# A change to a kernel

A Trainium2 kernel in raw Bass. Each change is traced through the code before it is run; then its result is given, and at the end why.

## The inputs

From the reference program:

~~~python
D_MODEL = 1024
BATCH = 1
SEQ = 256
DEPTH = 2
BRANCH_WIDTH = 512
N_BRANCHES = 3
SWA_Q_HEADS = 8
SWA_KV_HEADS = 2
SWA_GROUP = SWA_Q_HEADS // SWA_KV_HEADS
SWA_HEAD_DIM = BRANCH_WIDTH // SWA_Q_HEADS
WINDOW = 128
N_BUCKETS = 32
MAX_DISTANCE = 128
CONV_CHANNELS = BRANCH_WIDTH
CONV_WIDTH = 31
MLA_HEADS = 8
MLA_Q_RANK = 256
MLA_KV_RANK = 128
MLA_NOPE_DIM = 64
MLA_ROPE_DIM = 32
MLA_V_DIM = BRANCH_WIDTH // MLA_HEADS
ROPE_THETA = 10000.0
Q_BLOCK = 128
D_FF = 4 * D_MODEL
EPS = 1e-6
NEG_INF = -1e30
IN_SPLIT_SIZES = (
    SWA_Q_HEADS * SWA_HEAD_DIM,
    SWA_KV_HEADS * SWA_HEAD_DIM,
    SWA_KV_HEADS * SWA_HEAD_DIM,
    2 * CONV_CHANNELS,
    MLA_Q_RANK,
    MLA_KV_RANK,
    MLA_ROPE_DIM,
    N_BRANCHES * D_MODEL,
)
IN_COLS = sum(IN_SPLIT_SIZES)
IN_SPLIT_POINTS = tuple(sum(IN_SPLIT_SIZES[: i + 1]) for i in range(len(IN_SPLIT_SIZES) - 1))
DEPTH_2 = 1
GRID_W = 64
CTX_LEN = 256
H_RET = 4
RET_DK = 128
RET_DV = 128
RET_W = H_RET * RET_DV
def setup_inputs(seed=0):
    out = dict(first_inputs(seed))
    for name, value in second_inputs(seed + 1).items():
        if name != "x":
            out[name + "_2"] = value
    return out
def setup_inputs(seed=0):
    import zlib
    import numpy as np
    out = dict(_drawn_inputs(seed))
    spreads = {}
    factors = {'swa_sinks': 5.902,
     'g_q_norm': 4.025,
     'g_kv_norm': 3.303,
     'b_conv_ln': 3.579,
     'norm_mix_post_2': 4.203,
     'norm_ffn_post_2': 6.246,
     'gdn_a_log_2': 2.812,
     'ret_gn_w_2': 4.008,
     'gdn_norm_w_2': 4.677}
    for name, (base, spread) in spreads.items():
        noise = np.random.default_rng([zlib.crc32(name.encode()), seed]).standard_normal(out[name].shape)
        drawn = base * np.exp(spread * noise) if base else spread * noise
        out[name] = jnp.asarray(drawn.astype(out[name].dtype))
    for name, factor in factors.items():
        out[name] = (out[name] * factor).astype(out[name].dtype)
    return out
~~~

## The kernel

This version passes the check below. Parts that the changes do not touch are left out, as marked.

~~~python
from contextlib import ExitStack
import numpy as np
import concourse.bass as bass
import concourse.mybir as mybir
ALU = mybir.AluOpType
ACT = mybir.ActivationFunctionType
AX = mybir.AxisListType
F32 = mybir.dt.float32
I32 = mybir.dt.int32
F32R = mybir.dt.float32r
P = 128
D = 1024
# ... lines 13 to 27 left out
RH = 4
C = 128
EXPERTS = 64
# ... lines 31 to 56 left out
    return [groups[size].pop(0) for size in UNIT_SIZES]
ORDER_OF_UNITS = unit_order()
assert sorted(ORDER_OF_UNITS) == list(range(UNITS)) and UNITS % 2 == 0
def entries():
    out = [(-1, "main", EXPERTS)]
    for i, u in enumerate(ORDER_OF_UNITS):
        for r in unit_experts(u):
            out.append((i, "spare" if u >= MAIN_UNITS else "main", r))
    return out
ENTRIES = entries()
LP = {}
_at = 0
for _name, _n in (("g_mix", 8), ("g_mlp", 8), ("g_q", 2), ("g_kv", 1), ("w_dw", 4 * CONV_W), ("b_dw", 4),
                  ("g_ln", 4), ("b_ln", 4), ("sinks", 8)):
    LP[_name] = _at
    _at += _n
LP_COLS = _at
VP = {}
_at = 0
for _name, _n in (("g_final", 8), ("rel_bias", 256), ("c", 8), ("c_ctx", 8), ("b_mod", 48), ("mix_pre", 8),
                  ("mix_post", 8), ("ffn_pre", 8), ("ffn_post", 8), ("gdn_conv", 36), ("ret_gn", 4),
                  ("gdn_norm", 4), ("ret_decay", 8), ("a_log", 8), ("dt_bias", 8), ("router_bias", 64)):
    VP[_name] = _at
    _at += _n
VP_COLS = _at
CP = {}
# ... lines 83 to 89 stand in the diff
CP_COLS = _at
CP_FIRST = CP["dist"]
ARENA = 28160
def tables():
    t = np.zeros((P, CP_COLS), np.float32)
    def put(name, a):
        t[:a.shape[0], CP[name]:CP[name] + a.shape[1]] = a
    i = np.arange(P)
    put("ident", np.eye(P, dtype=np.float32))
    le = i[None, :] <= i[:, None]
    put("causal", np.where(np.concatenate([le, np.ones_like(le), le], 1), 0.0, NEG))
    put("band", np.where(np.concatenate([le, ~le, le], 1), 0.0, NEG))
    half = N_BUCKETS // 2
    thr = [b if b <= half else int(np.ceil(half * (128 / half) ** ((b - half) / half) - 1e-9))
           for b in range(N_BUCKETS)]
    put("thr", np.tile(np.array(thr, np.float32), (P, 1)))
    freq = np.exp(np.float32(-np.log(10000.0)) * np.arange(16, dtype=np.float32) / np.float32(16)).astype(np.float32)
    t[64:96, CP["rope_freq"]] = np.concatenate([freq, freq])
    t[64:96, CP["rope_sign"]] = np.repeat([-1.0, 1.0], 16)
    put("dist", (i[None, :] - i[:, None]).astype(np.float32))
    put("tri_f", (i[:, None] <= i[None, :]).astype(np.float32))
    put("tri_b", (i[:, None] >= i[None, :]).astype(np.float32))
    put("strict_f", (i[:, None] < i[None, :]).astype(np.float32))
    put("strict_b", (i[:, None] > i[None, :]).astype(np.float32))
    lf, lb = [], []
    for n in range(7):
        b = 1 << n
        pair = (i[:, None] // (2 * b)) == (i[None, :] // (2 * b))
# ... lines 118 to 125 stand in the diff
    inv = (np.float32(10000.0) ** (-np.arange(32, dtype=np.float32) / np.float32(32))).astype(np.float32)
    ang = np.concatenate([(n // 64)[:, None].astype(np.float32) * inv, (n % 64)[:, None].astype(np.float32) * inv], 1)
    put("cos2", np.cos(ang).astype(np.float32).reshape(2, P, 64).transpose(1, 0, 2).reshape(P, 128))
    put("sin2", np.sin(ang).astype(np.float32).reshape(2, P, 64).transpose(1, 0, 2).reshape(P, 128))
    return t
PAIRS = (["x_norm", "q0", "q1", "kv", "cq", "ckv"] + [f"u{i}" for i in range(4)] + ["c_norm"]
         + [f"qup{i}" for i in range(4)] + [f"kup{i}" for i in range(4)] + ["vup0", "vup1"]
         + [f"gate{i}" for i in range(12)][:10] + ["conv_mean", "gate10", "conv_var", "gate11"]
         + [f"branch{i}" for i in range(12)] + [f"out{i}" for i in range(4)] + ["mlp_norm"]
         + [f"up{i}" for i in range(16)] + [f"down{i}" for i in range(4)])
PAIR_AT = {name: n for n, name in enumerate(PAIRS)}
assert len(PAIRS) % 2 == 0
BANK_PAIRS = len(PAIRS) // 2
def at(l, per_layer, n):
    return l * per_layer + n
def build(nc, stream, experts, params_once, params_layer, consts, positions, ctx_t, x_t, small, wt_rows, out):
    with ExitStack() as ctx:
        def sb(name, shape, dt=F32):
            return ctx.enter_context(nc.sbuf_tensor(name, shape, dt))
        def sem(name):
            return ctx.enter_context(nc.semaphore(name))
        ps = ctx.enter_context(nc.psum_tensor("ps", [P, 8, 512], F32))
        mem_at = -(-nc.sbuf_base // 32) * 32
        mem = sb("mem", [P, SLOTS * CHUNK + ARENA])
        arena = mem[:, SLOTS * CHUNK:]
        def placed(name, at_, dims, dt=F32R):
# ... lines 152 to 159 left out
        def carve(at_, *dims):
            n = int(np.prod(dims))
            v = arena[:, at_:at_ + n]
            if len(dims) == 1:
                return v
            names = "abc"[:len(dims)]
            return v.rearrange(f"p ({' '.join(names)}) -> p {' '.join(names)}", **dict(zip(names, dims)))
# ... lines 167 to 301 left out
        MOD_FIRST = 4
# ... lines 303 to 308 left out
        near = carve(2048, 2 * C // 8, C)
        far = carve(10752, 2 * C // 8, 2 * C)
        bias_rows = nc.dram_tensor("bias_rows", (C, HEADS, 384), F32, kind="Internal").ap()
# ... lines 312 to 340 left out
                        sp.dma_start(dst, src.rearrange("p (q k) -> p q k", q=2)).then_inc(s_bs, 16)
        def load_bias(sp):
            sp.wait_ge(s_bs, 16 * 6 * QG)
            sp.dma_start(bias[:, :, :], bias_rows).then_inc(s_bl, 16)
        c2 = carve(0, CP_COLS - CP_FIRST)
        hT = carve(2820, KT, 2 * T)
        vr = carve(6916, 4, RH, C)
        qr = carve(8964, 2, RH, C)
        qrT = carve(9988, RH, T)
        krT = carve(11012, RH, T)
        gpre = carve(12036, 8, 2, T + 2)
        gqpre = carve(12036 + 8 * 2 * (T + 2), 4, T + 2)
        gvT = carve(17196, RH, 2 * T)
        gkT = carve(19244, RH, 2 * T)
        gqT = carve(21292, RH, T)
        gkt = carve(22316, 4, RH, C)
        gvt = carve(24364, 4, RH, C)
        w_small = carve(26412, 640)
        sm = carve(27052, 1100)
        ctxT = bias[:, :, :].rearrange("p h k -> p (h k)")[:, 0:KT * T].rearrange("p (k t) -> p k t", k=KT)
        sq_x = carve(23552, KT, T)
        sq2 = carve(12036, KT, 2 * T)
        bflat = bias[:, :, :].rearrange("p h k -> p (h k)")
        kr = bflat[:, 0:2048].rearrange("p (t h d) -> p t h d", t=4, h=RH)
        o_ret = bflat[:, 2048:3072].rearrange("p (t h d) -> p t h d", t=2, h=RH)
        o_gdn = qr
# ... lines 367 to 372 stand in the diff
        r_qs = [carve(14596, RH, T), carve(15620, RH, T)]
        r_dm = carve(16644, RH, C)
        r_tmp = hT[:, 0:4, 0:C]
        rgT = carve(6916, 4, T)
        gzT = carve(7940, 4, T)
        gates_early = carve(9988, 4, T)
        gates_late = carve(22316, 12, T)
        sq_post = carve(22316, KT, T)
        def gates2(a, n):
            return gates_early[:, a:a + n, :] if a < 4 else gates_late[:, a - 4:a - 4 + n, :]
        EARLY = [("rg", n) for n in range(4)] + [("gz", n) for n in range(4)] + [("ga", n) for n in range(4)]
        def early_home(n):
            nm, k = EARLY[n]
            return {"rg": rgT, "gz": gzT, "ga": gates_early}[nm][:, k, :]
        ryT = carve(12036, 4, T)
        gyT = carve(13060, 4, T)
        merged2 = carve(14084, KT, T)
        mo = carve(16132, KT, T)
        oh = carve(18180, 2, RH, C)
        stat3 = carve(8964, 2 * T)
        h2T = carve(2820, KT, T)
        gu_at = [0, CHUNK, 2 * CHUNK, SLOTS * CHUNK + 4872, SLOTS * CHUNK + 8968]
        dn_at = [SLOTS * CHUNK + 13064 + 2048 * n for n in range(5)] + [SLOTS * CHUNK + 384]
        gu = [placed(f"expert_in_{n}", gu_at[n], [CHUNK], F32) for n in range(IN_RING)]
        dn = [placed(f"expert_out_{n}", dn_at[n], [2048], F32) for n in range(OUT_RING)]
        xg = [mem[:, 3 * CHUNK + 2048 * n:3 * CHUNK + 2048 * (n + 1)].rearrange("p (k s) -> p k s", k=KT) for n in range(2)]
# ... lines 399 to 438 left out
        def C2(name, n=C, start=0):
# ... lines 440 to 442 left out
        beta = sm[:, 32:64].rearrange("p (t c) -> p t c", t=4)
# ... lines 444 to 451 left out
        cdec = sm[:, 200:208]
        gmix = sm[:, 208:224].rearrange("p (s k) -> p s k", s=2)
        gpost = sm[:, 224:232]
        gffn = sm[:, 232:240]
        gpost2 = sm[:, 240:248]
        r8 = sm[:, 248:256]
        r8b = sm[:, 256:264]
        ab = sm[:, 264:328].rearrange("p (t c) -> p t c", t=4)
        be = [sm[:, 328 + 4 * d:332 + 4 * d] for d in range(2)]
        ksc = sm[:, 336:340]
        tmp_b = sm[:, 340:372].rearrange("p (t c) -> p t c", t=4)
        STEPS = [(q, s) for q in range(2) for s in range(2)]
        def tile_of(q, s, d):
            return 2 * q + (s if d == 0 else 1 - s)
        RET_STEPS = [(q, s, d) for q, s in STEPS[:3] for d in range(2)]
        F2 = ["fin", "cnorm", "m0", "xnorm"] + [f"m{i}" for i in range(1, MOD_FIRST)] + ["mt0"] + [f"rk{t}" for t in range(4)]
        F2 += ["m4", "rq2", "rq3"] + [f"gk{h}" for h in range(4)] + ["m5", "gqA", "gqB", "m6"] + [f"gv{h}" for h in range(4)] + ["m7", "gab"]
        F2 += [f"l2k{h}" for h in range(4)] + ["rv0", "rv1", "l2qA", "l2qB", "rv2", "rv3", "mt1", "m8", "krT2", "krT3", "qrT2", "qrT3", "m9"]
        F2 += [f"gkt{t}" for t in range(4)] + ["m10", "rkv000", "rkv001", "gvt0", "gvt1", "m11", "rkv010", "rkv011", "gvt2", "gvt3", "mt2"]
        F2 += ["gcol", "rkv100", "rkv101", "oret2", "oret3"]
        for q, s in STEPS:
            for d in range(2):
                F2 += [f"Gr{q}{s}{d}"]
            for d in range(2):
                F2 += [f"KK{q}{s}{d}", f"Br{q}{s}{d}"]
            if q:
# ... lines 478 to 489 stand in the diff
            F2 += [f"S{q}{s}{d}" for d in range(2)] + [f"early{3 * i + 2}"]
        F2 += [f"ga{i}" for i in range(2, 6)] + ["ryT0", "ryT1", "gyT0", "gyT1", "ga6", "ga7"]
        F2 += [f"wr{i}" for i in range(4)] + [f"wg{i}" for i in range(4)] + [f"wo{i}" for i in range(4)] + ["mnorm", "fnorm"]
        F2_AT = {name: n for n, name in enumerate(F2)}
        assert len(F2_AT) == len(F2)
        full2 = [sem(f"result_full_{b}") for b in range(8)]
        free2 = [sem(f"result_free_{b}") for b in range(8)]
        events = {name: sem(name) for name in (
            "squares", "modulated", "unit_squares", "heads_ready",
            "decay_ready", "ret_keys_scaled", "ret_scores", "ret_scores_decayed",
            "spread", "level_mask", "inverse", "u_copied", "rhs", "w_copied", "spread_q", "vnew", "queries", "tail", "heads_normed", "branch_inputs", "merged2",
            "tables_full", "turned", "gathered", "gate_up_done", "hidden_turned", "down_done",
            "combined", "h2_rounded", "silu_done", "gathered_copied", "hidden_copied", "y_by_scalar",
            "h2_rest", "routing", "expert_hidden_ready", "picks_ready", "gives_ready", "y_by_vector",
            "scalar_step_2", "loads2",
            "mean_squares", "roots", "x_steps", "normed", "copied", "pads_clear", "conv_inputs",
            "convs", "decay_exps",
            "ret_exps", "exponents",
            "last", "relative", "decays",
            "gq_exp", "gates_ready_2",
            "router_exp",
            "mod_rows", "mod_turned", "x_out", "vector_step_2",
        )}
        in_landed = {"main": landed + [sem("expert_in_landed")], "spare": [sem(f"spare_in_landed_{n}") for n in range(IN_RING)]}
        out_landed = {kind: [sem(f"{kind}_out_landed_{n}") for n in range(OUT_RING)] for kind in ("main", "spare")}
        in_count, out_count, gate_up_at, down_at = [], [], [1, 2], [1]
# ... lines 516 to 538 left out
        def E_(name):
            return events[name]
        def b2(name):
            return F2_AT[name] % 8
        def bank2(name, *dims):
            v = ps[:, b2(name), :]
            return v if not dims else v.rearrange("p (a b) -> p a b", a=dims[0])
# ... lines 546 to 548 left out
        def got(eng, name):
            eng.wait_ge(full2[b2(name)], F2_AT[name] // 8 + 1)
        def read(eng, name):
            eng.sem_inc(free2[b2(name)], 1)
        def over(a, shape):
            return a.broadcast_to(shape)
        def heads_col(a, n=C):
            return a.rearrange("p (h o) -> p h o", o=1).broadcast_to([P, a.shape[1], n])
        def heads_row(a, h=RH):
            return a.rearrange("p (o n) -> p o n", o=1).broadcast_to([P, h, a.shape[1]])
        def second_tensor(pe):
# ... lines 560 to 648 left out
            def keys_values(n):
# ... lines 650 to 653 left out
                for h in range(4):
                    mm = nc.tensor.matmul(bank2(name)[:, h * P:(h + 1) * P], r_ks[n % 2][:, h, :], vr[:, tile_of(q, s, d), h, :], start=True, stop=True)
# ... lines 656 to 674 left out
            unit_sums([f"l2k{h}" for h in range(4)], gkt, 1)
            w = take()
            token_tiles("rv", w, (0, 1))
            unit_sums(["l2qA", "l2qB"], gvt, 5)
# ... lines 679 to 689 left out
            for t in range(4):
                turned(f"gkt{t}", lambda h: gkT[:, h, t * P:(t + 1) * P])
# ... lines 692 to 695 left out
            for t in (0, 1):
                turned(f"gvt{t}", lambda h: gvT[:, h, t * P:(t + 1) * P])
# ... lines 698 to 700 left out
            for t in (2, 3):
                turned(f"gvt{t}", lambda h: gvT[:, h, t * P:(t + 1) * P])
# ... lines 703 to 726 left out
            def heads4(name, lhs, rhs, more=None):
                room(pe, name)
                for h in range(4):
                    y = bank2(name)[:, h * P:(h + 1) * P]
                    mm = nc.tensor.matmul(y, lhs(h), rhs(h), start=True, stop=more is None)
                    if more is not None:
                        mm = nc.tensor.matmul(y, more[0](h), more[1](h), start=False, stop=True)
                done(mm, name)
            early_chunk = [None]
            def early(n):
                if n % 4 == 0:
                    early_chunk[0] = take()
                name = f"early{n}"
                room(pe, name)
                for k in range(KT):
                    a = ((n % 4) * KT + k) * P
                    mm = mul(bank2(name)[:, 0:T], early_chunk[0][:, a:a + P], xh(k), k == 0, k == KT - 1)
                done(mm, name)
                if n % 4 == 3:
                    spent()
            for i, (q, s) in enumerate(STEPS):
                def keys(d):
                    t = tile_of(q, s, d)
                    return lambda h: gkT[:, h, t * P:(t + 1) * P]
                for d in range(2):
                    pe.wait_ge(E_("spread"), 4 * i + d + 1)
                    heads4(f"Gr{q}{s}{d}", lambda h: buf[d][U][:, h, :], lambda h: C2("tri_f" if d == 0 else "tri_b"))
                for d in range(2):
                    heads4(f"KK{q}{s}{d}", keys(d), keys(d))
                    pe.wait_ge(E_("spread"), 4 * i + d + 3)
                    heads4(f"Br{q}{s}{d}", lambda h: buf[d][X][:, h, :], lambda h: T_("ident", P))
                if q:
                    for d in range(2):
# ... lines 760 to 780 stand in the diff
                    heads4(f"w{q}{s}{d}", lambda h: B[X][:, h, :], lambda h: B[XT][:, h, :])
                for d in range(2):
                    B = buf[d]
                    pe.wait_ge(E_("w_copied"), 2 * i + d + 1)
                    heads4(f"v{q}{s}{d}", lambda h: B[XT][:, h, :], lambda h: B[AT][:, h, :],
                           (lambda h: B[U][:, h, :], lambda h: state[d][:, h, :]))
                if q:
                    for d in range(2):
                        B = buf[d]
                        pe.wait_ge(E_("spread_q"), 2 * s + d + 1)
                        heads4(f"Gq{q}{s}{d}", lambda h: B[XT][:, h, :], lambda h: C2("tri_f" if d == 0 else "tri_b"))
                    for d in range(2):
                        B = buf[d]
                        pe.wait_ge(E_("vnew"), 2 * i + d + 1)
                        pe.wait_ge(E_("queries"), 2 * s + d + 1)
                        heads4(f"o{q}{s}{d}", lambda h: B[PT][:, h, :], lambda h: B[MT][:, h, :],
                               (lambda h: B[AT][:, h, :], lambda h: state[d][:, h, :]))
                for d in range(2):
                    B = buf[d]
                    pe.wait_ge(E_("vnew"), 2 * i + d + 1)
                    pe.wait_ge(E_("tail"), 2 * i + d + 1)
                    heads4(f"S{q}{s}{d}", lambda h: B[X][:, h, :], lambda h: B[MT][:, h, :])
                early(3 * i + 2)
            for i in range(1, 3):
                features([f"ga{2 * i}", f"ga{2 * i + 1}"], take(), xh, KT)
                spent()
# ... lines 807 to 831 left out
            for b in range(8):
                pe.wait_ge(free2[b], (len(F2) - b + 7) // 8)
# ... lines 834 to 989 left out
        def second_scalar(act):
# ... lines 991 to 999 left out
            def copy_mod(i):
# ... lines 1001 to 1005 left out
                read(act, f"m{i}")
# ... lines 1007 to 1024 left out
            for c in range(8):
                lg = V_("ret_decay", c)
                A(kdec[:, c:c + 1], C2("col", 1, 1 if c < 4 else 0), ACT.Exp, scale=lg)
                z = A(cdec[:, c:c + 1], lg, ACT.Exp, scale=float(C))
            z.then_inc(E_("ret_exps"), 1)
            for t in range(4):
                got(act, f"rk{t}")
                link(A(kr[:, t, :, :].rearrange("p h d -> p (h d)"), bank2(f"rk{t}"), ACT.Copy, scale=float(C ** -0.5)))
                read(act, f"rk{t}")
            act.sem_inc(E_("copied"), 1)
            copy_mod(4)
            for t in (2, 3):
                got(act, f"rq{t}")
                link(nc.scalar.copy(qr[:, t - 2, :, :].rearrange("p h d -> p (h d)"), bank2(f"rq{t}")))
                read(act, f"rq{t}")
# ... lines 1040 to 1044 left out
            def conv_read(name, n):
                act.wait_ge(E_("conv_inputs"), n)
                read(act, name)
# ... lines 1048 to 1055 left out
            for h in range(4):
                act.wait_ge(E_("convs"), h + 1)
                link(A(gkT[:, h, :], gkT[:, h, :], ACT.Silu))
                A(gkt[:, h, :, :].rearrange("p h d -> p (h d)"), gkT[:, h, :], ACT.Square).then_inc(E_("unit_squares"), 1)
# ... lines 1060 to 1062 left out
            for i in range(2):
                act.wait_ge(E_("convs"), 2 * i + 6)
                link(A(gqT[:, 2 * i:2 * i + 2, :], gqT[:, 2 * i:2 * i + 2, :], ACT.Silu))
                A(gvt[:, i, :, :].rearrange("p (a h) d -> p a (h d)", a=2), gqT[:, 2 * i:2 * i + 2, :], ACT.Square).then_inc(E_("unit_squares"), 1)
# ... lines 1067 to 1069 left out
            read(act, "gab")
            act.sem_inc(E_("copied"), 1)
            def copy_values(t):
                got(act, f"rv{t}")
                link(nc.scalar.copy(vr[:, t, :, :].rearrange("p h d -> p (h d)"), bank2(f"rv{t}")))
                read(act, f"rv{t}")
# ... lines 1076 to 1092 left out
            A(beta, ab[:, :, 8:16], ACT.Exp, scale=-1.0)
# ... lines 1094 to 1097 left out
            for t in (2, 3):
                got(act, f"krT{t}")
                link(nc.scalar.copy(krT[:, :, (t - 2) * P:(t - 1) * P], bank2(f"krT{t}", 4)))
                read(act, f"krT{t}")
            for t in (2, 3):
                got(act, f"qrT{t}")
                link(nc.scalar.copy(qrT[:, :, (t - 2) * P:(t - 1) * P], bank2(f"qrT{t}", 4)))
                read(act, f"qrT{t}")
            act.sem_inc(E_("copied"), 1)
            copy_mod(9)
            for t in range(4):
                got(act, f"gkt{t}")
                link(nc.scalar.copy(gkt[:, t, :, :], bank2(f"gkt{t}", 4)))
                read(act, f"gkt{t}")
# ... lines 1112 to 1118 left out
            def copy_turned_values(t):
                got(act, f"gvt{t}")
                link(nc.scalar.copy(gvt[:, t, :, :], bank2(f"gvt{t}", 4)))
                read(act, f"gvt{t}")
            copy_turned_values(0)
            copy_turned_values(1)
            copy_mod(11)
            act.wait_ge(E_("exponents"), 2)
            for d in range(2):
                for h in range(4):
                    z = A((r_dm if d == 0 else r_tmp)[:, h, :], distm[d], ACT.Exp, scale=V_("ret_decay", 4 * d + h))
            z.then_inc(E_("ret_exps"), 1)
            copy_turned_values(2)
            copy_turned_values(3)
            act.sem_inc(E_("copied"), 1)
            act.wait_ge(E_("decay_ready"), 3)
            link(A(egcol, gcol, ACT.Exp))
            act.sem_inc(E_("decay_exps"), 1)
            def copy_early(n):
                got(act, f"early{n}")
                link(nc.scalar.copy(early_home(n), bank2(f"early{n}")[:, 0:T]))
                read(act, f"early{n}")
            for i, (q, s) in enumerate(STEPS):
                for d in range(2):
                    g = f"{q}{s}{d}"
                    B = buf[d]
                    act.wait_ge(E_("last"), 2 * i + d + 1)
                    A(eglast[d], glast[d], ACT.Exp)
                    link(A(etail[d], etail[d], ACT.Exp))
                    act.wait_ge(E_("relative"), 2 * i + d + 1)
                    link(A(B[PT], B[PT], ACT.Exp))
# ... lines 1150 to 1156 stand in the diff
                        read(act, f"U{n}_{q}{s}{d}")
                        act.sem_inc(E_("u_copied"), 1)
                for d in range(2):
                    got(act, f"w{q}{s}{d}")
                    link(A(buf[d][U], bank2(f"w{q}{s}{d}", 4), ACT.Copy, scale=-1.0))
                    read(act, f"w{q}{s}{d}")
                    act.sem_inc(E_("w_copied"), 1)
                for d in range(2):
                    got(act, f"v{q}{s}{d}")
                    link(nc.scalar.copy(buf[d][MT], bank2(f"v{q}{s}{d}", 4)))
                    read(act, f"v{q}{s}{d}")
                    act.sem_inc(E_("vnew"), 1)
                if q:
                    for d in range(2):
                        got(act, f"Gq{q}{s}{d}")
                        link(A(buf[d][AT], bank2(f"Gq{q}{s}{d}", 4), ACT.Exp))
                        read(act, f"Gq{q}{s}{d}")
                        act.sem_inc(E_("gq_exp"), 1)
                copy_early(3 * i + 2)
            link(A(gates_early, gates_early, ACT.Tanh, scale=0.5))
            for i in range(2, 4):
                got(act, f"ga{i}")
                link(A(gates2(2 * i, 2), bank2(f"ga{i}", 2), ACT.Tanh, scale=0.5))
                read(act, f"ga{i}")
            for n in range(2):
                act.wait_ge(E_("mean_squares"), n + 10)
# ... lines 1183 to 1186 left out
            for i in range(4, 8):
                got(act, f"ga{i}")
                link(A(gates2(2 * i, 2), bank2(f"ga{i}", 2), ACT.Tanh, scale=0.5))
                read(act, f"ga{i}")
# ... lines 1191 to 1255 left out
        l2 = [a.rearrange("p h d -> p (h d)") for a in [gkt[:, h, :, :] for h in range(4)] + [gvt[:, h, :, :] for h in range(2)]]
        rowb = [carve(27432 + 128 * n, C) for n in range(2)]
        distm = [carve(27688 + 128 * n, C) for n in range(2)]
        def sync_tail(sp):
# ... lines 1260 to 1264 left out
            for n, (i, kind, r) in enumerate(ENTRIES):
                if n == 0 or kind != "main":
                    continue
# ... lines 1268 to 1276 left out
        def spare_loads(pool):
# ... lines 1278 to 1283 left out
            for n, (i, kind, r) in enumerate(ENTRIES):
                if kind != "spare":
                    continue
# ... lines 1287 to 1291 left out
        def second_vector(dve):
# ... lines 1293 to 1299 left out
            read(dve, "fin")
# ... lines 1301 to 1307 left out
            def add_mod(name, first, last, scales):
# ... lines 1309 to 1313 left out
                read(dve, name)
                for n in scales:
                    link(ts(modT[:, 8 * n:8 * n + 8, :], modT[:, 8 * n:8 * n + 8, :], 1.0, None, ALU.add))
            for name, o, n in (("cnorm", T, 2), ("xnorm", 0, 3)):
# ... lines 1318 to 1320 left out
                read(dve, name)
# ... lines 1322 to 1347 left out
            s1, s2 = (carve(27432 + 256 * n, RH, C // 2) for n in range(2))
            for t in range(2):
                cos = heads_row(C2("cos2", 64, 64 * t))
                sin = heads_row(C2("sin2", 64, 64 * t))
                for a in (kr[:, 2 + t, :, :], qr[:, t, :, :]):
# ... lines 1353 to 1357 left out
                    tt(a1, a1, s2, ALU.subtract)
                    link(tt(a2, a2, s1, ALU.add))
            dve.sem_inc(E_("heads_ready"), 1)
            ts(rowb[0], C2("row"), 1.0, None, ALU.add)
            link(ts(rowb[1], C2("row"), -1.0, float(C), ALU.mult, ALU.add))
# ... lines 1363 to 1366 left out
            def scale_keys(n):
# ... lines 1368 to 1371 left out
                tt(r_ks[n % 2], kr[:, tile_of(q, s, d), :, :], heads_col(kdec[:, 4 * d:4 * d + 4]), ALU.mult).then_inc(E_("ret_keys_scaled"), 1)
# ... lines 1373 to 1381 left out
            def unit_root(h):
# ... lines 1383 to 1385 left out
                read(dve, name)
# ... lines 1387 to 1398 left out
            for h in range(6):
# ... lines 1400 to 1402 left out
                else:
                    a = gqT[:, 2 * (h - 4):2 * (h - 4) + 2, :]
                    z = stt(a, l2[h].rearrange("p (a t) -> p a t", a=2), float(C ** -0.5), a, ALU.mult, ALU.mult)
# ... lines 1406 to 1417 left out
            link(ts(beta, beta, 1.0, None, ALU.add))
            link(nc.vector.reciprocal(beta, beta))
            dve.sem_inc(E_("decay_ready"), 1)
            prev = [None, None]
            for n, (q, s, d) in enumerate(RET_STEPS):
                if n == 4:
# ... lines 1424 to 1429 left out
                    read(dve, "gcol")
# ... lines 1431 to 1442 left out
                read(dve, name)
# ... lines 1444 to 1455 left out
            for t in (2, 3):
# ... lines 1457 to 1462 left out
                read(dve, name)
# ... lines 1464 to 1467 left out
            for i, (q, s) in enumerate(STEPS):
                for d in range(2):
                    t = tile_of(q, s, d)
                    e = slice(4 * d, 4 * d + 4)
                    cp(buf[d][U], heads_col(la[:, t, e])).then_inc(E_("spread"), 1)
                for d in range(2):
                    t = tile_of(q, s, d)
                    e = slice(4 * d, 4 * d + 4)
                    cp(buf[d][X], heads_col(beta[:, t, e])).then_inc(E_("spread"), 1)
                    tt(be[d], beta[:, t, e], egcol[:, t, e], ALU.mult)
                for d in range(2):
                    t = tile_of(q, s, d)
                    e = slice(4 * d, 4 * d + 4)
                    g = f"{q}{s}{d}"
                    B = buf[d]
                    tri = heads_row(C2("tri_f" if d == 0 else "tri_b"))
                    got(dve, "Gr" + g)
                    Gr = bank2("Gr" + g, 4)
                    lastcol = Gr[:, :, (C - 1) if d == 0 else 0]
                    cp(glast[d], lastcol)
                    tt(etail[d], lastcol, gcol[:, t, e], ALU.subtract)
                    link(tt(B[PT], Gr, heads_col(gcol[:, t, e]), ALU.subtract))
                    read(dve, "Gr" + g)
                    dve.sem_inc(E_("last"), 1)
                    link(tt(B[PT], B[PT], tri, ALU.mult))
                    dve.sem_inc(E_("relative"), 1)
                for d in range(2):
                    g = f"{q}{s}{d}"
                    B = buf[d]
                    strict = heads_row(C2("strict_f" if d == 0 else "strict_b"))
                    got(dve, "KK" + g)
                    link(tt(B[AT], bank2("KK" + g, 4), strict, ALU.mult))
                    read(dve, "KK" + g)
                    got(dve, "Br" + g)
                    link(tt(B[AT], B[AT], bank2("Br" + g, 4), ALU.mult))
                    read(dve, "Br" + g)
                    dve.wait_ge(E_("decays"), 2 * i + d + 1)
                    link(tt(B[AT], B[AT], B[PT], ALU.mult))
                    lev = "level_f" if d == 0 else "level_b"
                    link(tt(B[MT], B[AT], heads_row(C2(lev)), ALU.mult))
                    dve.sem_inc(E_("level_mask"), 1)
# ... lines 1509 to 1515 stand in the diff
                        if n == 0:
                            got(dve, "U" + g)
# ... lines 1518 to 1528 stand in the diff
                            link(tt(B[PT], B[PT], heads_row(C2("tri_f" if d == 0 else "tri_b")), ALU.mult))
# ... lines 1530 to 1551 stand in the diff
                    link(tt(buf[d][X], gkt[:, t, :, :], heads_col(etail[d]), ALU.mult))
                    dve.sem_inc(E_("tail"), 1)
                if q:
                    for d in range(2):
                        t = tile_of(q, s, d)
                        got(dve, f"v{q}{s}{d}")
                        link(cp(buf[d][XT], heads_col(la[:, t, 4 * d:4 * d + 4])))
                        dve.sem_inc(E_("spread_q"), 1)
                    for d in range(2):
                        t = tile_of(q, s, d)
                        dve.wait_ge(E_("gq_exp"), 2 * s + d + 1)
                        link(tt(buf[d][AT], buf[d][AT], gqT[:, :, (t - 2) * P:(t - 1) * P], ALU.mult))
                        dve.sem_inc(E_("queries"), 1)
                    for d in range(2):
                        t = tile_of(q, s, d)
                        got(dve, f"o{q}{s}{d}")
                        o = o_gdn[:, t - 2, :, :]
                        if s == 0:
                            link(cp(o, bank2(f"o{q}{s}{d}", 4)))
                        else:
                            link(tt(o, o, bank2(f"o{q}{s}{d}", 4), ALU.add))
                        read(dve, f"o{q}{s}{d}")
                for d in range(2):
                    name = f"S{q}{s}{d}"
                    got(dve, name)
                    for h in range(4):
                        z = stt(state[d][:, h, :], state[d][:, h, :], eglast[d][:, h:h + 1], bank2(name)[:, h * P:(h + 1) * P], ALU.mult, ALU.add)
                    link(z)
                    read(dve, name)
            for n, o in enumerate((o_ret, o_gdn)):
                o3 = o.rearrange("p t h d -> p (t h) d")
                q3 = oh.rearrange("p t h d -> p (t h) d")
                col = lambda a: a.rearrange("p (g o) -> p g o", o=1).broadcast_to([P, 8, C])
                if n == 0:
                    link(red(r8b, o3, AX.X, ALU.add))
                    link(ts(r8b, r8b, 1.0 / C, None, ALU.mult))
                    link(tt(o3, o3, col(r8b), ALU.subtract))
                link(tt(q3, o3, o3, ALU.mult))
                link(red(r8, q3, AX.X, ALU.add))
                link(ts(r8, r8, 1.0 / C, EPS, ALU.mult, ALU.add))
                nc.vector.reciprocal(r8, r8).then_inc(E_("mean_squares"), 1)
                dve.wait_ge(E_("roots"), n + 10)
                link(tt(o3, o3, col(r8), ALU.mult))
                dve.sem_inc(E_("heads_normed"), 1)
            dve.wait_ge(E_("gates_ready_2"), 1)
            for nm, dst, g, z_ in (("ryT", ryT, "ret_gn", rgT), ("gyT", gyT, "gdn_norm", gzT)):
                for t in range(2):
# ... lines 1599 to 1602 left out
                    read(dve, f"{nm}{t}")
                dve.sem_inc(E_("branch_inputs"), 1)
            dve.wait_ge(E_("gates_ready_2"), 2)
            for n, nm in enumerate(("wr", "wg")):
                for i in range(4):
# ... lines 1608 to 1612 left out
                    read(dve, name)
                    if n:
                        tt(m, m, g, ALU.add).then_inc(E_("merged2"), 1)
            for i in range(4):
# ... lines 1617 to 1621 left out
                read(dve, f"wo{i}")
            got(dve, "mnorm")
            inv(stat3[:, 0:T], bank2("mnorm")[:, 0:T], D)
            read(dve, "mnorm")
# ... lines 1626 to 1633 left out
            read(dve, "fnorm")
# ... lines 1635 to 1649 left out
            for t in range(2):
# ... lines 1651 to 1664 left out
                link(red(ssum, wt[:, t, :], AX.X, ALU.add))
# ... lines 1666 to 1668 left out
            for i in range(4):
                dve.wait_ge(E_("h2_rounded"), i + 1)
                o = slice(512 * (i % 2), 512 * (i % 2) + 512)
                tt(h2_lo[i // 2][:, o], ps[:, 4 + i, :], h2_hi[i // 2][:, o].bitcast(F32), ALU.subtract).then_inc(E_("h2_rest"), 1)
            row, E = C2("row"), slice(0, EXPERTS)
            ts(token_id[:, 0:1], C2("col", 1), 1.0, None, ALU.add)
            ts(token_id[:, 1:2], C2("col", 1), 129.0, None, ALU.add)
            ts(token_row[:, 0:P], row, 1.0, None, ALU.add)
            ts(token_row[:, P:T], row, 129.0, None, ALU.add)
            cp(expert_id[E, 0, :], C2("col", 1)[E].broadcast_to([EXPERTS, P]))
            link(ts(expert_id[E, 1, :], C2("col", 1)[E].broadcast_to([EXPERTS, P]), -1000.0, None, ALU.add))
# ... lines 1680 to 1687 left out
            link(red(rank, scr[0], AX.X, ALU.add))
            ts(by_rank, row[E, 0:EXPERTS], rank, None, ALU.is_equal)
# ... lines 1690 to 1697 left out
            link(ts(steps, row[E, 0:4], float(BLOCK), cap, ALU.mult, ALU.add))
            link(ts(steps, steps, load_of, None, ALU.is_lt))
            link(red(spare_n[E, 0:1], steps, AX.X, ALU.add))
# ... lines 1701 to 1715 left out
            ts(scr[0][:, 0:SPARE_BLOCKS], row[E, 0:SPARE_BLOCKS], spare_at, None, ALU.is_ge)
            ts(by_spare, row[E, 0:SPARE_BLOCKS], part[1], None, ALU.is_lt)
            link(ts(part[2], spare_at, float(BLOCK), float(P * MAIN_UNITS), ALU.mult, ALU.add))
            link(tt(by_spare, by_spare, scr[0][:, 0:SPARE_BLOCKS], ALU.mult))
            link(tt(part[2], part[2], part[3], ALU.subtract))
# ... lines 1721 to 1727 left out
            ts(p3, C2("col", 1), 3.0, None, ALU.mult)
# ... lines 1729 to 1751 left out
            red(weight8, match.rearrange("p t j e -> p (t j) e"), AX.X, ALU.add)
# ... lines 1753 to 1758 left out
            tt(own_slot, row.rearrange("p (o s) -> p o s", o=1).broadcast_to([P, 16, P]), spread(slots, P), ALU.is_equal)
            link(tt(in_unit[:, :, 1, :], row[:, 0:UNITS].rearrange("p (o q) -> p o q", o=1).broadcast_to([P, 16, UNITS]), spread(unit8, UNITS), ALU.is_equal))
# ... lines 1761 to 1776 left out
            for i in range(UNITS):
# ... lines 1778 to 1784 left out
                for half in range(2):
                    dve.wait_ge(E_("y_by_scalar"), 2 * i + half + 1)
                    o = slice(512 * half, 512 * half + 512)
                    tt(y_lo[:, o], ps[:, 2 + half, :], y_hi[:, o].bitcast(F32), ALU.subtract).then_inc(E_("y_by_vector"), 1)
# ... lines 1789 to 1803 left out
        def _(sp):
# ... lines 1805 to 1818 left out
        def _(pool):
            spare_loads(pool)
        @block.tensor
        def _(pe):
# ... lines 1823 to 2063 left out
        def _(act):
# ... lines 2065 to 2195 left out
        def _(dve):
# ... lines 2197 to 2205 left out
            def bias_masks():
                link(nc.vector.tensor_copy(pos_f[:, :], pos_i[:, 0:T]))
                id4 = T_("ident", P)
                nc.vector.tensor_reduce(lane[:, :], id4.rearrange("p (g b) -> p b g", g=QG), AX.X, ALU.add)
                nc.vector.tensor_reduce(group[:, :], id4.rearrange("p (g b) -> p g b", g=QG), AX.X, ALU.add)
                rel0 = VP["rel_bias"]
                tt(delta[:, 8:256], vec[:, rel0 + 8:rel0 + 256], vec[:, rel0:rel0 + 248], ALU.subtract)
# ... lines 2213 to 2218 left out
                link(nc.vector.tensor_reduce(thr_of[:, :], picked[:, 0, :], AX.X, ALU.add))
# ... lines 2220 to 2222 left out
                link(ts(own_q[:, :, :], own_q[:, :, :], thr_of[:, 0:1], None, ALU.subtract))
                link(nc.vector.tensor_reduce(own[:, :], picked[:, :, :], AX.X, ALU.add))
                tt(bias_w[:, :].rearrange("p (g h) -> p g h", g=QG), own[:, :].rearrange("p (o h) -> p o h", o=1).broadcast_to([P, QG, HEADS]),
                   group[:, :].rearrange("p (g o) -> p g o", o=1).broadcast_to([P, QG, HEADS]), ALU.mult).then_inc(s_reach, 1)
                for t, m in enumerate((near, far)):
                    n = C * (t + 1)
# ... lines 2229 to 2236 left out
            def angles():
# ... lines 2238 to 2242 left out
                c2 = float(np.float32(0.0019350051879882812))
# ... lines 2244 to 2259 left out
            for l in range(LAYERS):
                ts(half_w[:, :], lay_all[:, l, LP["w_dw"]:LP["w_dw"] + 4 * CONV_W], 0.5, None, ALU.mult)
                def norm(name, cols, n, dst, g_name, src):
# ... lines 2263 to 2267 left out
                    if n == 4:
# ... lines 2269 to 2272 left out
                        for g in range(4):
                            dve.wait_ge(s_hh, at(l, 20, g + 1))
                            dve.wait_ge(s_hx, at(l, 4, g + 1))
                            z = tt(hm_lo[:, 2 * g:2 * g + 2, :], dst[:, 2 * g:2 * g + 2, :], hm_hi[:, 2 * g:2 * g + 2, :].bitcast(F32), ALU.subtract)
# ... lines 2277 to 2334 left out
                def soften(n):
# ... lines 2336 to 2347 left out
                    for t, (a, e) in enumerate(SEG):
                        z = nc.vector.tensor_reduce(nmax[:, n % 3, t:t + 1], p_[:, a:e], AX.X, ALU.max)
# ... lines 2350 to 2374 left out
                for k in range(4):
                    z = tt(conv[:, k, :], conv[:, k, :], stat[:, 0, :], ALU.subtract)
# ... lines 2377 to 2400 left out
                def rest_half(n):
# ... lines 2402 to 2404 left out
                    tt(slot_lo[c % SLOTS][:, o], slot_raw[c % SLOTS][:, o], w_hi[:, n % 3, :].bitcast(F32), ALU.subtract).then_inc(s_wl, 1)
# ... lines 2406 to 2415 left out
                for i in range(16):
# ... lines 2417 to 2419 left out
                    tt(ff_lo[:, 2 * i:2 * i + 2, :], r, ff_hi[:, 2 * i:2 * i + 2, :].bitcast(F32), ALU.subtract).then_inc(s_hd, 1)
# ... lines 2421 to 2437 left out
def _chunks(parts):
    out, cur, n = [], [], 0
    for a in parts:
        if n + a.shape[1] > CHUNK:
            cur.append(np.zeros((P, CHUNK - n), np.float32))
            out.append(np.concatenate(cur, 1))
# ... lines 2444 to 2446 left out
    cur.append(np.zeros((P, CHUNK - n), np.float32))
    out.append(np.concatenate(cur, 1))
# ... lines 2449 to 2451 left out
def _layer_stream(w_in, w_q_up, w_kv_up, w_branch, w_out, w_up, w_down):
    r = np.arange
    parts = [_tiles(w_in, np.concatenate([r(64 * j, 64 * j + 64), r(64 * (j + 4), 64 * (j + 4) + 64)])) for j in range(4)]
# ... lines 2455 to 2458 left out
    c2 += [_tiles(w_kv_up, np.concatenate([r(128 * h + 64, 128 * h + 128) for h in range(8)]))]
# ... lines 2460 to 2466 left out
    return np.concatenate([_chunks(parts), _chunks(c2), _chunks(u), _chunks(rest)])
def _mix_stream(w_in, w_ret, w_gdn, w_o):
    r = np.arange
    S = 2064
# ... lines 2471 to 2476 left out
    return np.concatenate([_chunks(parts), _chunks(rest)])
# ... lines 2478 to 2481 left out
def arrays_of(i):
# ... lines 2483 to 2488 left out
    stream = np.concatenate(stream)
    assert stream.shape[0] == MOD_CHUNKS + LAYERS * LAYER_CHUNKS + MIX_CHUNKS, stream.shape
    gate = np.concatenate([a["w_gate_2"][0], a["w_sh_gate_2"]])
    up = np.concatenate([a["w_up_2"][0], a["w_sh_up_2"]])
    down = np.concatenate([a["w_down_2"][0], a["w_sh_down_2"]])
# ... lines 2494 to 2496 left out
    experts = np.concatenate([gu, dn], 2)
    lay = np.zeros((P, LAYERS, LP_COLS), np.float32)
    for l in range(LAYERS):
        dw = a["w_dw"][l][:, 0, :].T.reshape(4, P, CONV_W).transpose(1, 0, 2).reshape(P, -1)
        lay[:, l, :] = np.concatenate([_columns(a["g_mix"][l]), _columns(a["g_mlp"][l]), _columns(a["g_q_norm"][l]),
# ... lines 2502 to 2506 left out
    vec = np.concatenate([_columns(a["g_final"]), _everywhere(a["rel_bias"]), _columns(a["c_2"][0]),
# ... lines 2508 to 2514 left out
    pos = np.concatenate([_everywhere(pos), _columns(pos)], 1)
    return {"stream": stream, "experts": experts, "params_once": np.ascontiguousarray(vec), "params_layer": lay,
            "consts": tables(), "positions": pos, "ctx_t": _rows(a["ctx_2"][0]), "x_t": _rows(a["x"][0]),
            "small": np.concatenate([_tiles(a["w_in_2"][0], np.arange(2048, 2064)), _tiles(a["w_router_2"][0], np.arange(EXPERTS))], 1)}
# ... lines 2519 to 2533 left out
    got = r.results[0]["out_0"]
    return np.ascontiguousarray(got.transpose(2, 1, 0).reshape(1, T, D))
~~~

## The check

Each version is built for the chip and then run in the instruction-level simulator with its race detector on. The run must end, and the outputs must be finite and agree with the reference within bounds. A version can fail by a data race, a semaphore race, a deadlock, NaN or inf, wrong values, a read of memory that it has not written, or a refusal by the build. The simulator fills memory that was never written with NaN and refuses most reads of bytes that still belong to an earlier tile. The race detector takes semaphore waits and drains, with what follows from them, as order. Queue order serves between TensorE's matmuls and transposes, except in the row-tile case below; on another engine it does not order a compute instruction's write after an earlier compute instruction's read, whatever the distance. It also counts as data races, when nothing orders them, two engines on one PSUM bank and 32-partition quadrant, reads included; two matmuls from different row tiles of one tiling mode into one bank and quadrant; and two Pool instructions in which different Q7 cores both read or both write the same 16 partitions, the cores being counted from each operand's start partition. A wait on an engine's compute instruction covers its earlier compute instructions. Most reads of SBUF or PSUM bytes last written under another tensor's name are refused, padding included.

## Change 1, to the kernel above

~~~diff
--- before.py
+++ after.py
@@ -83,7 +83,7 @@
 _at = 0
 for _name, _n in (("ident", 128), ("causal", 384), ("band", 384), ("thr", 32), ("rope_freq", 1), ("rope_sign", 1),
                   ("dist", 128), ("tri_f", 128), ("tri_b", 128), ("strict_f", 128), ("strict_b", 128),
-                  ("level_f", 7 * 128), ("level_b", 7 * 128), ("row", 128), ("col", 4),
+                  ("level_f", 4 * 128), ("level_b", 4 * 128), ("row", 128), ("col", 4),
                   ("cos2", 128), ("sin2", 128)):
     CP[_name] = _at
     _at += _n
@@ -118,8 +118,8 @@
         low = pair & ((i[:, None] // b) % 2 == 1) & ((i[None, :] // b) % 2 == 0)
         lf.append(low.T)
         lb.append(low)
-    put("level_f", np.concatenate(lf, 1).astype(np.float32))
-    put("level_b", np.concatenate(lb, 1).astype(np.float32))
+    for name, m in (("level_f", lf), ("level_b", lb)):
+        put(name, np.concatenate([m[0], m[1] | m[2], m[3] | m[4], m[5] | m[6]], 1).astype(np.float32))
     put("row", np.tile(i[None, :].astype(np.float32), (P, 1)))
     put("col", np.stack([i, P - 1 - i, i + 1, P - i], 1).astype(np.float32))
     n = np.arange(T)
@@ -367,6 +367,9 @@
         stat2 = carve(11012, 2 * T)
         buf = [[carve(12036 + 3072 * d + 512 * n, RH, C) for n in range(6)] for d in range(2)]
         AT, MT, X, XT, U, PT = range(6)
+        walk = [carve(11012 + 512 * d, RH, C) for d in range(2)]
+        def inverse_at(i, n, stage, d):
+            return 2 * (9 * i + (3 * n - 2 + stage if n else 0)) + d + 1
         state = [carve(18180 + 512 * d, RH, C) for d in range(2)]
         r_prev = [[carve(12036 + 512 * (2 * d + s), RH, C) for s in range(2)] for d in range(2)]
         r_ks = [carve(14084, RH, C), hT[:, 4:8, 0:C]]
@@ -478,12 +481,14 @@
                 F2 += [f"KQ{q}{s}{d}" for d in range(2)]
             i = STEPS.index((q, s))
             F2 += [f"early{3 * i}"]
-            for n in range(7):
+            for n in range(4):
                 F2 += [f"U{n}_{q}{s}{d}" for d in range(2)]
                 if n == 0:
                     F2 += [f"early{3 * i + 1}"]
+                    continue
+                F2 += [f"W{w}{n}_{q}{s}{d}" for w in range(2) for d in range(2)]
                 for d in range(2):
-                    F2 += ([f"XU{n}_{q}{s}{d}"] if 0 < n < 6 else []) + ([f"UX{n}_{q}{s}{d}"] if n else [])
+                    F2 += ([f"XU{n}_{q}{s}{d}"] if n < 3 else []) + [f"UX{n}_{q}{s}{d}"]
             F2 += [f"w{q}{s}{d}" for d in range(2)] + [f"v{q}{s}{d}" for d in range(2)]
             if q:
                 F2 += [f"Gq{q}{s}{d}" for d in range(2)] + [f"o{q}{s}{d}" for d in range(2)]
@@ -760,21 +765,29 @@
                         t = tile_of(q, s, d)
                         heads4(f"KQ{q}{s}{d}", keys(d), lambda h: gqT[:, h, (t - 2) * P:(t - 1) * P])
                 early(3 * i)
-                for n in range(7):
+                for n in range(4):
                     for d in range(2):
                         B = buf[d]
-                        pe.wait_ge(E_("level_mask"), 2 * (7 * i + n) + d + 1)
+                        pe.wait_ge(E_("level_mask"), 2 * (4 * i + n) + d + 1)
                         if n:
-                            pe.wait_ge(E_("inverse"), 2 * (6 * i + n - 1) + d + 1)
+                            pe.wait_ge(E_("inverse"), inverse_at(i, n - 1, 2, d))
                         heads4(f"U{n}_{q}{s}{d}", lambda h: B[MT][:, h, :], lambda h: B[X][:, h, :] if n else T_("ident", P))
                     if n == 0:
                         early(3 * i + 1)
-                    for d in range(2) if n else ():
+                        continue
+                    for d in range(2):
                         B = buf[d]
-                        pe.wait_ge(E_("u_copied"), 2 * (6 * i + n - 1) + d + 1)
-                        if n < 6:
-                            heads4(f"XU{n}_{q}{s}{d}", lambda h: B[XT][:, h, :], lambda h: B[U][:, h, :])
-                        heads4(f"UX{n}_{q}{s}{d}", lambda h: B[U][:, h, :], lambda h: B[XT][:, h, :])
+                        pe.wait_ge(E_("u_copied"), 2 * (3 * i + n - 1) + d + 1)
+                        heads4(f"W0{n}_{q}{s}{d}", lambda h: B[U][:, h, :], lambda h: B[XT][:, h, :])
+                    for d in range(2):
+                        pe.wait_ge(E_("inverse"), inverse_at(i, n, 0, d))
+                        heads4(f"W1{n}_{q}{s}{d}", lambda h: buf[d][U][:, h, :], lambda h: walk[d][:, h, :])
+                    for d in range(2):
+                        B = buf[d]
+                        pe.wait_ge(E_("inverse"), inverse_at(i, n, 1, d))
+                        if n < 3:
+                            heads4(f"XU{n}_{q}{s}{d}", lambda h: walk[d][:, h, :], lambda h: B[U][:, h, :])
+                        heads4(f"UX{n}_{q}{s}{d}", lambda h: B[U][:, h, :], lambda h: walk[d][:, h, :])
                 for d in range(2):
                     B = buf[d]
                     pe.wait_ge(E_("rhs"), 2 * i + d + 1)
@@ -1150,7 +1163,7 @@
                     act.sem_inc(E_("decays"), 1)
                 copy_early(3 * i)
                 copy_early(3 * i + 1)
-                for n in range(1, 7):
+                for n in range(1, 4):
                     for d in range(2):
                         got(act, f"U{n}_{q}{s}{d}")
                         link(nc.scalar.copy(buf[d][U], bank2(f"U{n}_{q}{s}{d}", 4)))
@@ -1509,7 +1522,7 @@
                 for d in range(2):
                     B = buf[d]
                     tt(B[XT], heads_row(T_("ident", P)), B[MT], ALU.subtract)
-                for n in range(7):
+                for n in range(4):
                     for d in range(2):
                         B = buf[d]
                         g = f"{n}_{q}{s}{d}"
@@ -1518,11 +1531,16 @@
                             link(tt(B[X], heads_row(T_("ident", P)), bank2("U" + g, 4), ALU.subtract))
                             read(dve, "U" + g)
                             dve.sem_inc(E_("inverse"), 1)
-                        if n < 6:
+                        if n < 3:
                             lev = "level_f" if d == 0 else "level_b"
                             got(dve, "U" + g)
                             link(tt(B[MT], B[AT], heads_row(C2(lev, C, C * (n + 1))), ALU.mult))
                             dve.sem_inc(E_("level_mask"), 1)
+                        else:
+                            t = tile_of(q, s, d)
+                            tt(B[AT], gvt[:, t, :, :], heads_col(beta[:, t, 4 * d:4 * d + 4]), ALU.mult)
+                            got(dve, "U" + g)
+                            tt(B[X], gkt[:, t, :, :], heads_col(be[d]), ALU.mult)
                     if q and n == 0:
                         for d in range(2):
                             B = buf[d]
@@ -1530,22 +1548,24 @@
                             got(dve, f"KQ{q}{s}{d}")
                             link(tt(B[PT], B[PT], bank2(f"KQ{q}{s}{d}", 4), ALU.mult))
                             read(dve, f"KQ{q}{s}{d}")
+                    for w in range(2) if n else ():
+                        for d in range(2):
+                            name = f"W{w}{n}_{q}{s}{d}"
+                            got(dve, name)
+                            link(tt(walk[d], buf[d][XT], bank2(name, 4), ALU.subtract))
+                            read(dve, name)
+                            dve.sem_inc(E_("inverse"), 1)
                     for d in range(2) if n else ():
                         B = buf[d]
                         g = f"{n}_{q}{s}{d}"
-                        if n == 6:
-                            t = tile_of(q, s, d)
-                            tt(B[AT], gvt[:, t, :, :], heads_col(beta[:, t, 4 * d:4 * d + 4]), ALU.mult)
-                            got(dve, "U" + g)
-                            tt(B[X], gkt[:, t, :, :], heads_col(be[d]), ALU.mult)
-                        if n < 6:
+                        if n < 3:
                             got(dve, "XU" + g)
                             link(tt(B[X], B[X], bank2("XU" + g, 4), ALU.subtract))
                             read(dve, "XU" + g)
                         got(dve, "UX" + g)
                         link(tt(B[XT], B[XT], bank2("UX" + g, 4), ALU.subtract))
                         read(dve, "UX" + g)
-                        dve.sem_inc(E_("inverse" if n < 6 else "rhs"), 1)
+                        dve.sem_inc(E_("inverse" if n < 3 else "rhs"), 1)
                 for d in range(2):
                     t = tile_of(q, s, d)
                     got(dve, f"w{q}{s}{d}")
~~~

### Trace

1. Hunks, in order.
- CP: "level_f" and "level_b" go from 7 * 128 to 4 * 128 columns each, so every later name moves.
- tables(): the masks become m0, m1|m2, m3|m4, m5|m6.
- New `walk` at 11012 + 512*d, and `inverse_at`.
- F2: levels 0..3, with W0 and W1 results.
- TensorE: level_mask, inverse and u_copied targets, plus the W0 and W1 products.
- ScalarE: U copies for n in 1..3.
- VectorE: masks for n < 3, the AT and X rewrite moved, new walk updates, rhs at n = 3.

2. Does merging two levels keep the inverse exact? Level n joins four blocks (2 to 8, 8 to 32, 32 to 128), so N = XL satisfies N^4 = 0 and the inverse is X - NX + N²X - N³X. W0 gives walk = XT - U^T XT. W1 gives XT - U^T walk. UX gives XT - U^T walk again. That is Horner's form with three terms. XU uses walk^T U, which is the same sum for X. Level 0 joins two blocks and needs one term. The algebra closes.

3. Semaphore counts. `inverse` per step: n=0 gives 2, n=1 and n=2 give 6 each, and n=3 gives 4 (its UX raises rhs), a total of 18 = 2*9. For i=0: inverse_at(0,0,2,0)=1. For n=1, d=0, stages 0, 1 and 2 give 3, 5 and 7. For n=2, stage 2 gives 2*6+1=13. For n=3, stages 0 and 1 give 15 and 17, and d=1 ends at 18. For i=3 the last is 2*(27+8)+2=72. VectorE raises d=0 before d=1 in each stage, so every target names its own increment. `level_mask`: one initial plus three per d gives 4, matching 2*(4*i+n). `u_copied`: three per d in each step, matching 2*(3*i+n-1). All agree.

4. Banks and result order. The F2 order for n=1 is U U W0 W0 W1 W1 XU UX XU UX, and TensorE issues exactly that. VectorE reads W0 for both d, W1 for both d, then XU and UX. For n=3 XU is absent on both sides. Could a full bank block it? A name reuses the bank of the name eight places back: for UX of d=1 that is W0 of d=0, released long before. The U banks of n = 1, 2 and 3 are released by ScalarE after its copies. Per step the old list had 2+30+4=36 such names and the new has 2+20+8=30. The difference is 24 over four steps, a multiple of 8, so later names keep their banks. No cycle appears.

5. Where does `walk` lie? 11012..12036, exactly krT and part of stat2. krT is written by ScalarE copies and serves the retention products, whose results oret2 and oret3 precede the step loop in F2. The first walk write follows `got(dve, name)` for W0, a completed later TensorE product; the Trainium skill states matmuls start and complete in program order, so earlier krT reads are covered. stat2's accesses are in omitted lines. gates_early ends at 11012, so it does not overlap. W1 rewrites walk only after `got` on W1, which read it. The next W0 follows `got` on UX. No overlap remains here.

6. Moved AT and X writes at n=3. The last AT read is the linked mask product at n=2. X was last read by U3, and `got(dve, "U" + g)` stands before the X write. The W0 subtraction and its link follow, and rhs is raised only after the UX link. TensorE's XU at n=2 had already been collected. This closes.

7. Which tables move? From "dist", the old offsets are: dist 0, tri_f 128, tri_b 256, strict_f 384, strict_b 512, level_f 640, level_b 1536, row 2432, col 2560, cos2 2564, sin2 2692, end 2820. The new ones are level_f 640, level_b 1152, row 1664, col 1792, cos2 1796, sin2 1924, end 2052. c2 is sized from CP_COLS, hT stays at 2820, and C2 reads through the names. The loads therefore follow.

8. Does any fixed address depend on the old offsets? `dn_at = [...] + [SLOTS * CHUNK + 384]` places expert_out_5 at arena 384 for 2048 columns, 384..2432. Before the change that range was exactly strict_f, strict_b and both level tables, ending at the first column of row. After it, the range holds row at 1664..1792 and col at 1792..1796 as well. The line is unchanged context.

9. Are row and col still read when that ring slot fills? VectorE uses them after the deltanet: `row, E = C2("row")`, `ts(token_id[:, 0:1], C2("col", 1), ...)`, `by_rank`, `ts(p3, C2("col", 1), 3.0, ...)`, and as late as `tt(own_slot, row...)` and `in_unit`. All are in the routing before `for i in range(UNITS)`. The strict and level tables have no printed reader after the step loop, so the old placement let expert_out_5 be filled during routing, the natural purpose of the exact fit. tri_f and tri_b below 384 are likewise spared.

10. Would a wait hold the DMA until own_slot and in_unit are done? The load loops of sync_tail are left out, so its waits cannot be quoted. No hunk alters them, so any wait was likely written for a region that ended where `row` began. A wait that happened to follow routing would save it. Without one, the weight DMA writes row and col while VectorE reads them, and no printed semaphore orders the two. If the bytes land first, the read meets another tensor's name and garbage indices.

11. Weighing: algebra, counts, banks and walk all hold. The fault found is the fixed expert_out_5 slot, which now covers row and col. The first symptom forecast is an unordered DMA write against VectorE's routing reads. A refused read of the other tensor's bytes is the near alternative. The unseen load wait leaves some chance of a pass.

Verdict before the run: it fails with a data race (chance of passing: 24 in 100).

### Result

The version failed with a data race.

~~~text
RaceCondition: Single-core race (core 0)
WRITE(expert_out_5_73) without proper synchronization with prior op READ(mem) which is DVE instruction #1457, but this WRITE is only synchronized with DVE instructions through #1455. The current op is SDMA packets on HWDGE queue of SP (qSPDynamicHW) engines 0,1,2,3,4,5,6,7,8,9,10,11,12,13,14,15 (#133 on engine 0).
Prior Instruction I-18418 : DVE TensorScalarPtr wait:S[vector_step_2]>=382 out=[dt.float32@mem_set+16310:[[44544, 128], [1, 1]]] in=[dt.float32@mem_set+18176:[[44544, 128], [1, 1]], 3] op0=AluOpType.mult reverse0=False op1=AluOpType.bypass reverse1=False apply_transpose=False is_tensor_scalar_addr=False is_scalar_tensor_tensor=False is_tensor_tensor_scan=False negate_second_output=False 
Current Instruction I-405 :  SP DMACopy out=[dt.float32@expert_out_5_73_set:[[2048, 128], [1, 2048]], R64[SP_bcreg0_lo:SP_bcreg0_hi]] in=[dt.float32@in_experts_set:R[SP_tmp_403][[6144, 128], [1, 2048]], R64[SP_bcreg0_lo:SP_bcreg0_hi]] queue=qSPDynamicHW mode=Copy oob_is_err=True cce_op=AluOpType.bypass single_packet=False ant_dge_precooked=True  update:S[main_out_landed_5]+=16
~~~

## Trying a fix

Steps 8 to 11 found it. The READ(mem) at 18176 is `col`: the row of 44544 less ARENA 28160 leaves 16384, plus 1792. `expert_out_5_73` covers 384 to 2432 and waits for DVE only through #1455, before #1457. A repair must put `row` back at 2432.

~~~diff
--- before.py
+++ after.py
@@ -84,5 +84,5 @@
 for _name, _n in (("ident", 128), ("causal", 384), ("band", 384), ("thr", 32), ("rope_freq", 1), ("rope_sign", 1),
                   ("dist", 128), ("tri_f", 128), ("tri_b", 128), ("strict_f", 128), ("strict_b", 128),
-                  ("level_f", 4 * 128), ("level_b", 4 * 128), ("row", 128), ("col", 4),
+                  ("level_f", 4 * 128), ("level_b", 4 * 128), ("under_expert_out", 6 * 128), ("row", 128), ("col", 4),
                   ("cos2", 128), ("sin2", 128)):
     CP[_name] = _at
~~~

The 768 unused columns run from 1664 to 2432, so `row` and `col` lie just past `expert_out_5`, and `cos2` and `sin2` regain their places. The tables end at 2820 again, where `hT` begins, so no space is lost against the kernel before the change. The four merged masks and the walk stay. The race stopped the run after the step loop, but wrong values there would show only at the end; that and accesses in left-out lines are the remaining risk. Chance of passing: 86 in 100.

The patched version passed the check.

The pass confirms that moving `row` and `col` out of the slot removes the race, and that no second fault shows in the check; it was not run on a chip. The patch cures the overlap without adding order, and gives up the 768 columns that the merge had freed. "A repair must put `row` back at 2432" is too strong: any free place outside 384 to 2432 for both `row` and `col` would also have served, and so would a wait that holds this DMA until their last VectorE read.

## Why change 1 failed

The check takes only semaphore waits and drains, with what follows from them, as order between an SP DMA write and an earlier VectorE read. Before the change these reads needed none, because the slot ended where "row" began, so the two touched disjoint bytes. A chip is exposed too: the Trainium skill calls unsynchronized concurrent access to one memory a real hazard, and weight bytes could replace the indices.

The trace in hindsight. The forecast was right. Steps 7 and 8 decided it: the recomputed offsets put "row" and "col" under `expert_out_5`.

Step 4 is false in "for UX of d=1 that is W0 of d=0". At n=1 and n=2, eight places back is U of d=1. At n=3 it is UX of d=1 from n=2. No deadlock follows either way.

Step 5 is false in "part of stat2": stat2 is 512 columns from 11012, wholly inside walk's 1024.

Step 10 rested on the left-out load lines, and its claim about what any wait was written for was a guess. The result settles its doubt: the order that the DMA waits for stops short of the read. The patched version passes with the four merged masks and the walk in place.

To carry over. When a change resizes entries of a packed table, recompute where every later entry lands and compare it with each buffer placed at a literal address over that table, including who still reads the moved entries when that buffer is filled.
